# A change to a kernel

A Trainium2 kernel in raw Bass. Each change is traced through the code before it is run; then its result is given, and at the end why.

## The inputs

From the reference program:

~~~python
D_MODEL = 1024
BATCH = 1
SEQ = 256
DEPTH = 2
HEAD_DIM = 64
EPS = 1e-6
SWA_Q_HEADS = 8
SWA_KV_HEADS = 2
SWA_GROUP = SWA_Q_HEADS // SWA_KV_HEADS
WINDOW = 128
BLOCK = 128
SWA_WIDTH = SWA_Q_HEADS * HEAD_DIM
KV_WIDTH = SWA_KV_HEADS * HEAD_DIM
SSM_WIDTH = D_MODEL // 2
SSM_GROUP_CH = 16
SSM_GROUPS = SSM_WIDTH // SSM_GROUP_CH
SSM_STATE = 64
DT_MIN = 0.001
DT_MAX = 0.1
EVEN_IN = SWA_WIDTH + 2 * KV_WIDTH + SSM_WIDTH
EVEN_MIX = SWA_WIDTH + SSM_WIDTH
SB_HEADS = D_MODEL // HEAD_DIM
SB_WIDTH = SB_HEADS * HEAD_DIM
SB_BLOCK = 128
D_FF = -(-8 * D_MODEL // (3 * 256)) * 256
N_EVEN = (DEPTH + 1) // 2
N_ODD = DEPTH // 2
DEPTH_2 = 1
M_HEADS = 4
M_HEAD_DIM = 128
M_WIDTH = M_HEADS * M_HEAD_DIM
CONV_W = 4
CHUNK = 128
A_HEADS = 8
A_HEAD_DIM = 64
A_WIDTH = A_HEADS * A_HEAD_DIM
DIL_PATTERNS = ((128, 1), (512, 4), (2048, 16))
N_BUCKETS = 32
MAX_DISTANCE = 2048
MIX_WIDTH = M_WIDTH + A_WIDTH
IN_COLS = 3 * M_WIDTH + 2 * M_HEADS + 3 * A_WIDTH
PEER_HEADS = 8
def setup_inputs(seed=0):
    out = dict(first_inputs(seed))
    for name, value in second_inputs(seed + 1).items():
        if name != "x":
            out[name + "_2"] = value
    return out
def setup_inputs(seed=0):
    import zlib
    import numpy as np
    out = dict(_drawn_inputs(seed))
    spreads = {}
    factors = {'even_norm': 7.186,
     'q_norm': 8.0,
     'k_norm': 8.0,
     'sinks': 4.777,
     'ssm_a_re': 8.0,
     'ssm_b_re': 3.072,
     'ssm_b_im': 3.118,
     'ssm_c_re': 3.052,
     'ssm_c_im': 3.043,
     'ssm_b_glu': 8.0,
     'odd_norm': 4.078,
     'norm1_g_2': 4.67,
     'conv_b_2': 6.433,
     'ig_b_2': 200.0,
     'mh_norm_g_2': 8.0,
     'skip_m_2': 8.0,
     'qn_g_2': 8.0,
     'kn_g_2': 8.0,
     'norm2_g_2': 8.0,
     'w_query_2': 5.814,
     'sub_keys1_2': 5.986,
     'sub_keys2_2': 5.9,
     'expert_u_2': 6.449,
     'expert_v_2': 5.792}
    for name, (base, spread) in spreads.items():
        noise = np.random.default_rng([zlib.crc32(name.encode()), seed]).standard_normal(out[name].shape)
        drawn = base * np.exp(spread * noise) if base else spread * noise
        out[name] = __import__('jax').numpy.asarray(drawn.astype(out[name].dtype))
    for name, factor in factors.items():
        out[name] = (out[name] * factor).astype(out[name].dtype)
    return out
~~~

## The kernel

This version passes the check below. Parts that the changes do not touch are left out, as marked.

~~~python
from contextlib import ExitStack
import numpy as np
import concourse.bass as bass
from concourse import mybir
P = 128
D = 1024
T = 256
NT = T // P
KC = D // P
RING = 3
UNROLL = 2 * RING
FC = 2816 // P
HD = 64
SG = 16
LC = 4
NB = T // LC
# ... lines 17 to 39 left out
ROUND = 12582912.0
PI_LO = 3.1415925
TURN = 2.0 * PI_LO
NORMS = ["even_norm", "mlp0_norm", "odd_norm", "mlp1_norm", "mix_norm", "peer_norm"]
# ... lines 44 to 57 left out
SMALL = ["x0", "x1", "first", "const", "param", "ssm", "keys", "mix"]
SMALL_N = {"x0": 1, "x1": 1, "first": 1, "const": 1, "param": 1, "ssm": 3, "keys": 1, "mix": 3}
# ... lines 60 to 83 left out
AT = {name: n for n, name in enumerate(STRIPS)}
# ... lines 85 to 87 left out
def _columns(table, widths):
    at = 0
    for name, width in widths:
        table[name] = (at, at + width)
        at += width
    return at
N_CONST = _columns(CONST, [
    ("ident", P), ("eps", 1), ("ones", P), ("head_sel", P), ("all_sel", MH * MH),
    ("neg_tri", P), ("neg_ones", P), ("iota", P),
# ... lines 97 to 99 left out
N_PARAM = _columns(PARAM, [
    ("even_norm", KC), ("mlp0_norm", KC), ("odd_norm", KC), ("mlp1_norm", KC), ("mix_norm", KC),
    ("peer_norm", KC), ("q_norm", 1), ("k_norm", 1), ("sinks", NH), ("a_re", SG), ("a_im", SG),
    ("log_dt", SG), ("ssm_d", 4), ("b_glu", 4), ("conv_w", 16), ("conv_b", 4), ("ig_b", 1),
    ("fg_b", 1), ("mh_norm", MH), ("skip", MH), ("qn", 4), ("kn", 4)])
def build(nc, A, out):
    with ExitStack() as ctx:
        def sb(name, shape, dt=F32):
            return ctx.enter_context(nc.sbuf_tensor(name, shape, dt))
# ... lines 109 to 123 left out
        const = sb("const", [P, N_CONST])
# ... lines 125 to 132 left out
        arena = sb("arena", [P, ARENA])
        ps = ctx.enter_context(nc.psum_tensor("ps", [P, 8, 512], F32))
        def k(name, a=0, b=None):
            lo, hi = CONST[name]
            return const[:, lo + a:(hi if b is None else lo + b)]
        def prm(name, a=0, b=None):
            lo, hi = PARAM[name]
            return param[:, lo + a:(hi if b is None else lo + b)]
        class Lay:
            def __init__(self, at=0):
                self.at = at
            def __call__(self, *shape):
                n = int(np.prod(shape))
# ... lines 146 to 148 left out
                if len(shape) == 2:
                    v = v.rearrange("p (a b) -> p a b", a=shape[0])
                if len(shape) == 3:
                    v = v.rearrange("p (a b c) -> p a b c", a=shape[0], b=shape[1])
# ... lines 153 to 156 left out
        e_u = L(4, LC, NB)
        e_qk = L(5, T)
        e_v = L(NT, P)
        e_B = L(2, 4, P)
        e_BC = L(2, 2, SG * 16).rearrange("p a b (c d) -> p a b c d", d=16)
        e_F = L(2, SG, LC * 32).rearrange("p a b (c d) -> p a b c d", d=32)
        e_xin = Lay(L.at)(2, SG, NB)
        e_E = L(2, LC - 1, 4 * P).rearrange("p a b (c d) -> p a b c d", d=P)
        e_K = L(4, LC - 1, P)
        e_cos = L(SG, NB)
        e_sin = L(SG, NB)
        e_m = L(SG, NB)
        e_sq_at = L.at
        e_sq = L(5, T)
        e_rt = L(5, T)
        e_S = [xn[:, :, :].rearrange("p a b -> p (a b)")[:, 0:12 * P].rearrange("p (a b) -> p a b", a=4),
               Lay(e_sq_at)(4, 3 * P)]
        e_p = L(24, SG)
        e_pw = L(2, LC - 1, SG)
        e_z = L(2, 2, 4 * NB)
        e_zt = L(2, 2, 4 * NB)
        e_h = L(2, 2, 4 * (NB + 1)).rearrange("p a b (c d) -> p a b c d", d=NB + 1)
        e_sm = L(6, 2 * NH)
        e_mark = L.at
        e_X = L(2, LC, SG * 32).rearrange("p a b (c d) -> p a b c d", d=32)
# ... lines 182 to 185 left out
        e_Ec = L(2, LC - 1, SG * 16).rearrange("p a b (c d) -> p a b c d", d=16)
        e_tmp = L(2, SG * 48)
# ... lines 188 to 190 left out
        e_Fc = L(2, SG, LC * 16).rearrange("p a b (c d) -> p a b c d", d=16)
# ... lines 192 to 264 left out
        turns_done = sem("turns_done")
        sines_ready = sem("sines_ready")
# ... lines 267 to 373 left out
        dve_chain = sem("dve_chain")
# ... lines 375 to 377 left out
        class Chain:
            def __init__(self, eng, s):
                self.eng, self.s, self.n = eng, s, 0
            def add(self, ins):
                self.n += 1
                ins.then_inc(self.s, 1)
            def wait(self):
                self.eng.wait_ge(self.s, self.n)
            def link(self, ins):
                self.add(ins)
                self.wait()
# ... lines 389 to 403 left out
        def small_wait(eng, name):
            eng.wait_ge(small_in[SMALL.index(name)], 16 * SMALL_N[name])
        @block.sync
        def _(sp):
# ... lines 408 to 415 left out
            small_load(sp, "ssm", e_rt[0:16, 1:5, :].rearrange("p a b -> p (a b)"), A["head_rows"])
            small_load(sp, "const", const[:, N_FIRST:], A["const"][:, N_FIRST:])
# ... lines 418 to 433 left out
        def _(pe):
# ... lines 435 to 583 left out
            def norm(i):
# ... lines 585 to 588 left out
                for a in range(NT):
                    if i == 0:
                        small_wait(pe, "x%d" % a)
# ... lines 592 to 639 left out
            def head_spread(rows, table, chunks, bank):
                table = table.rearrange("p a b -> p (a b)")
                for n, c in enumerate(chunks):
                    mm = pe.matmul(ps[:, bank + n // 2, (n % 2) * T:(n % 2 + 1) * T],
                                   table[0:16, c * P:(c + 1) * P], rows[0:16, 0, :], start=True, stop=True)
# ... lines 645 to 656 left out
            def even():
# ... lines 658 to 666 left out
                def block_in():
                    pe.wait_ge(in_ready, 2 * (LC - 1))
                    pe.wait_ge(evac, nproj[0])
                    for j in range(4):
                        for part in range(2):
                            for t in range(LC):
                                for q in range(4):
                                    lo, at = 32 * q, (2 * j + part) * NB
                                    m = (e_E[lo:lo + 32, part, LC - 2 - t, j, :] if t < LC - 1
                                         else e_B[lo:lo + 32, part, j, :])
                                    mm = pe.matmul(ps[:, 4 + q, at:at + NB], m, e_u[lo:lo + 32, j, t, :],
# ... lines 678 to 694 left out
                def y_at(j, t, n=1):
                    return ps[:, 4 + j % 2, t * NB:(t + n) * NB]
# ... lines 697 to 707 left out
                def y_state(j):
                    pe.wait_ge(back, j + 1)
                    for t in range(LC):
                        for part in range(2):
                            for q in range(4):
                                last = t == LC - 1
                                mm = pe.matmul(y_at(j, t)[32 * q:32 * q + 32], e_F[:, part, 4 * j + q, 0 if last else t + 1, :],
                                               e_h[:, j % 2, part, q, 1:NB + 1] if last
                                               else e_h[:, j % 2, part, q, 0:NB],
# ... lines 717 to 756 left out
                small_wait(pe, "const")
                small_wait(pe, "ssm")
# ... lines 759 to 770 left out
                head_spread(e_rt, e_rt[:, 1:5, :], range(5), 1)
                proj_fm(("even", "u", 3))
                attention(0, e_qk, EVEN_HEADS)
# ... lines 774 to 878 left out
            def mix():
# ... lines 880 to 902 left out
                small_wait(pe, "mix")
# ... lines 904 to 975 left out
            def peer():
# ... lines 977 to 987 left out
                for s in range(2 * PH):
                    proj_fm(("peer", "q", s), None if s else 5)
                    if s == 1:
                        small_wait(pe, "keys")
# ... lines 992 to 1071 left out
        def _(sc):
            small_load(sc, "first", const[:, 0:N_FIRST], A["const"][:, 0:N_FIRST])
# ... lines 1074 to 1085 left out
            def high_to(n):
                for m in range(split[0], min(n + 1, NS)):
                    high(m)
                split[0] = max(split[0], n + 1)
# ... lines 1090 to 1092 left out
            def norm(i):
                if i == 0:
                    small_wait(sc, "first")
                first = 0 if i == 0 else AT[LASTS[i - 1]] + 1
                ch.add(sc.activation(stat[:, 6:7], k("eps"), ACT.Sqrt))
                if i:
                    high_to(first + 1)
                def parts():
                    for c in range(KC):
                        sc.wait_ge(turned, KC * i + 2 * (c // 2) + 2)
                        sc.activation(hT_hi[:, c, :], norm_at(i, c), ACT.Copy,
                                      scale=prm(NORMS[i], c, c + 1)).then_inc(hT_high, 1)
                for a in range(NT):
# ... lines 1106 to 1109 left out
                    else:
                        small_wait(sc, "x%d" % a)
                    ch.link(sc.activation(xn[:, a, :], x_s[:, a, :], ACT.Square, accum_out=stat[:, a:a + 1]))
                    sc.activation(stat[:, 2 + a:3 + a], stat[:, a:a + 1], ACT.Sqrt, bias=k("eps"),
                                  scale=1.0 / D).then_inc(roots, 1)
# ... lines 1115 to 1120 left out
                if i == 0:
                    high_to(0)
                    small_wait(sc, "param")
                    sc.activation(e_p[:, 0, :], prm("log_dt"), ACT.Exp).then_inc(prm_act, 1)
# ... lines 1125 to 1127 left out
                    sc.activation(e_p[:, 9, :], e_p[:, 6, :], ACT.Sin).then_inc(prm_act, 1)
                    sc.activation(e_p[:, 10, :], e_p[:, 7, :], ACT.Sin).then_inc(prm_act, 1)
                if i not in SCALED_OUT:
                    parts()
                high_to(first + RING - 1)
            def out_of(name, dst, src=None, func=ACT.Copy, width=T, **kw):
                high_to(AT[name] + RING - 1)
# ... lines 1135 to 1138 left out
            def out_of_pair(name, g, dst):
                high_to(AT[name + (2 * g + 1,)] + RING - 1)
                sc.wait_ge(strip_done, AT[name + (2 * g + 1,)] + 1)
                b = 4 + nproj[0] % 2
                nproj[0] += 1
                for a in range(NT):
                    ins = sc.activation(dst[:, a, g * T:(g + 1) * T], ps[:, b, a * T:(a + 1) * T], ACT.Copy,
                                        scale=stat[:, 4 + a:5 + a])
                ins.then_inc(evac, 1)
            def even():
                def in_wide_of(part):
                    sc.wait_ge(in_pow, part + 1)
                    for g in range(2):
                        rows, cols = slice(g * HD, (g + 1) * HD), slice(16 * g, 16 * g + 16)
                        sc.activation(e_X[rows, part, 1:LC, :, cols], e_Ec[rows, part],
                                      ACT.Copy).then_inc(in_wide, 1)
                def out_wide_of(part):
                    sc.wait_ge(out_pow, part + 1)
                    for g in range(2):
                        rows = slice(g * HD, (g + 1) * HD)
                        sc.activation(e_F[rows, part, :, :, 16 * g:16 * g + 16], e_Fc[rows, part],
                                      ACT.Copy).then_inc(out_ready, 1)
                def out_and_square(name, c):
                    high_to(AT[name] + RING - 1)
                    sc.wait_ge(strip_done, AT[name] + 1)
                    b = 4 + nproj[0] % 2
                    nproj[0] += 1
                    ch.add(sc.activation(e_qk[:, c, :], ps[:, b, 0:T], ACT.Copy))
                    sc.activation(e_sq[:, c, :], ps[:, b, 0:T], ACT.Square).then_inc(evac, 1)
                def out_u(j):
                    out_of(("even", "u", j), e_u[:, j],
                           lambda b: ps[:, b, 0:T].rearrange("p (b s) -> p s b", s=LC))
                def exps(g):
                    sc.wait_ge(shifted, g + 1)
                    two = e_sm[:, 2, :].rearrange("p (a h) -> p a h", a=2)[:, :, 4 * g:4 * g + 4]
                    sc.activation(two, two, ACT.Exp).then_inc(exp_done, 1)
                    for n in range(4):
                        s = e_S[g][:, n, :]
                        for part, at in ((s[:, 0:P], 4 * g + n), (s[:, P:3 * P], NH + 4 * g + n)):
                            sc.activation(part, part, ACT.Exp, bias=e_sm[:, 4, at:at + 1],
                                          accum_out=e_sm[:, 1, at:at + 1]).then_inc(exp_done, 1)
                out_and_square(("even", "k", 0), 4)
                for j in range(3):
                    out_and_square(("even", "q", j), j)
                small_wait(sc, "ssm")
                sc.wait_ge(zeroed, 5)
                for g in range(2):
                    rows, cols = slice(g * HD, (g + 1) * HD), slice(16 * g, 16 * g + 16)
                    for part in range(2):
                        sc.activation(e_X[rows, part, 0, :, cols], e_BC[rows, 0, part],
                                      ACT.Copy).then_inc(in_wide, 1)
                out_and_square(("even", "q", 3), 3)
                in_wide_of(0)
                out_of(("even", "v", 0), e_zt[:, 0, 0, :])
                in_wide_of(1)
                high_to(AT[("even", "u", 2)])
                sc.wait_ge(sq_summed, 1)
                sc.activation(e_rt[0:16, 0, :], ps[0:16, 1, 0:T], ACT.Sqrt, bias=k("eps")[0:16],
                              scale=1.0 / HD).then_inc(rt_ready, 1)
                out_u(0)
                sc.wait_ge(v_turned, 1)
                sc.activation(e_v.rearrange("p a b -> p (a b)"), ps[:, 2, 0:T], ACT.Copy).then_inc(v_out, 1)
                out_u(1)
                for n in range(2 * (LC - 1)):
# ... lines 1203 to 1216 stand in the diff
                high_to(AT[("even", "out", 2)])
                def normalise(g):
                    sc.wait_ge(prob_scale, g + 1)
                    for n in range(4):
                        s = e_S[g][:, n, :]
                        for part, at in ((s[:, 0:P], 4 * g + n), (s[:, P:3 * P], NH + 4 * g + n)):
                            ins = sc.activation(part, part, ACT.Copy, scale=e_sm[:, 3, at:at + 1])
                    ins.then_inc(probs, 1)
                def turned_out(ns):
                    for n in ns:
                        sc.wait_ge(pT_done, n + 1)
                        sc.activation(e_PT[:, n, :], ps[:, n % 4, 0:3 * P], ACT.Copy).then_inc(pT_out, 1)
                exps(0)
                normalise(0)
                sc.wait_ge(x_done, 1)
                for q in range(4):
                    sc.activation(e_xin.rearrange("p a (j q) b -> p q j a b", q=4)[:, q],
                                  ps[:, 4 + q, :].rearrange("p (j a b) -> p j a b", j=4, a=2),
                                  ACT.Copy).then_inc(x_out, 1)
                sc.wait_ge(lag_done, 1)
                for q in range(4):
                    rows = slice(32 * q, 32 * q + 32)
                    sc.activation(e_K[rows, :, :, rows].rearrange("p a b c -> p (a b) c"),
                                  ps[rows, 0, 0:384].rearrange("p (a b) -> p a b", b=32),
                                  ACT.Copy).then_inc(lag_ready, 1)
                exps(1)
                turned_out(range(4))
                normalise(1)
                turned_out(range(4, NH))
                for j in range(4):
                    sc.wait_ge(pv_done, j // 2 * 2 + 2)
                    sc.activation(hT_hi[:, EVEN_SLOTS[j], :], ps[:, 6 + j // 2, (j % 2) * T:(j % 2 + 1) * T],
                                  ACT.Copy).then_inc(mix_high, 1)
                for j in range(4):
                    if j == 1:
                        high_to(AT[("even", "out", 3)])
                    if j == 2:
                        high_to(AT[("even", "out", 4)])
                    sc.wait_ge(y_sum, j + 1)
                    sc.activation(e_y[:, j, :], e_y[:, j, :], ACT.Gelu_apprx_tanh).then_inc(y_gelu, 1)
                    sc.wait_ge(y_gelu, j + 1)
                    sc.activation(hT_hi[:, j, :], e_y[:, j, :], ACT.Copy).then_inc(y_high, 1)
                sc.activation(stat[:, 7:8], k("eps"), ACT.Sigmoid)
                def sigmoid(c):
                    if c % 2 == 0:
                        sc.wait_ge(strip_done, AT[("even", "glu", c // 2)] + 1)
                    sc.activation(e_sq[:, c, :], ps[:, 6 + c // 2, (c % 2) * T:(c % 2 + 1) * T], ACT.Sigmoid,
                                  bias=prm("b_glu", c, c + 1)).then_inc(glu_sig, 1)
                def gated(c):
                    sc.wait_ge(glu_out, c + 1)
                    mix_split(0, e_mixT, [4 + c], EVEN_SLOTS)
                sigmoid(0)
                sigmoid(1)
                gated(0)
                sigmoid(2)
                gated(1)
                sigmoid(3)
                gated(2)
                high_to(AT[("even", "out", 5)])
                gated(3)
                high_to(AT[("even", "out", 7)])
            def mlp(n, name):
# ... lines 1279 to 1283 left out
                high_to(base + 3)
# ... lines 1285 to 1293 left out
                high_to(at + 2)
                silu(at, FC - 1)
                high_to(at + 3)
            def odd():
                high_to(AT[("odd", "v", 7)] + RING - 1)
                sc.wait_ge(diag_ready, 2 * NT + NT)
                for a in range(NT):
# ... lines 1301 to 1304 left out
                    for b in range(2):
                        sc.activation(o_v[:, a, 512 * b:512 * b + 512], ps[:, VALUE_BANKS[2 * a + b], :], ACT.Copy,
                                      scale=stat[:, 4 + a:5 + a]).then_inc(evac, 1)
                nproj[0] += 4
                def softplus(j):
# ... lines 1310 to 1313 left out
                    ch.link(sc.activation(o_t, o_t, ACT.Exp, scale=-1.0))
# ... lines 1315 to 1321 left out
                for j in range(8):
                    high_to(AT[("odd", "k", j)] + RING - 1)
# ... lines 1324 to 1327 left out
                high_to(AT[("odd", "out", 2)])
# ... lines 1329 to 1333 left out
                high_to(AT[("odd", "out", 3)])
                weights(7)
                high_to(AT[("odd", "out", 5)])
                sc.wait_ge(ov_out, 8)
                mix_split(1, o_mixT, [7])
                high_to(AT[("odd", "out", 7)])
            def mix():
                r = m_row[0:MH]
                def gates_in():
                    high_to(AT[("mix", "if", 0)] + RING - 1)
# ... lines 1344 to 1346 left out
                    ch.add(sc.activation(r[:, 0, :], r[:, 0, :], ACT.Identity, bias=prm("ig_b")[0:MH]))
                    ch.link(sc.activation(r[:, 1, :], m_row[FG_AT:FG_AT + MH, 1, :], ACT.Identity,
                                          bias=prm("fg_b")[FG_AT:FG_AT + MH]))
                    ch.link(sc.activation(r[:, 2, :], r[:, 1, :], ACT.Abs))
                    ch.add(sc.activation(r[:, 2, :], r[:, 2, :], ACT.Exp, scale=-1.0))
                def gates_log():
                    ch.wait()
                    sc.activation(r[:, 2, :], r[:, 2, :], ACT.Ln, bias=1.0).then_inc(gate_act, 1)
                def out_and_square(name, c):
                    high_to(AT[name] + RING - 1)
# ... lines 1357 to 1373 left out
                small_wait(sc, "mix")
# ... lines 1375 to 1382 left out
                high_to(AT[("mix", "ka", 1)] + RING)
# ... lines 1384 to 1387 left out
                sc.activation(r[:, 0, :], r[:, 5, :], ACT.Exp, scale=-2.0).then_inc(em_out, 1)
# ... lines 1389 to 1392 left out
                high_to(AT[("mix", "u", 1)] + RING - 1)
# ... lines 1394 to 1397 left out
                high_to(AT[("mix", "u", 3)] + RING - 1)
# ... lines 1399 to 1403 left out
                high_to(AT[("mix", "vm", 3)] + 1)
# ... lines 1405 to 1408 left out
                for h in range(MH):
                    sc.wait_ge(qkm_done, h + 1)
                    ch.add(sc.activation(m_qm[:, h, :], ps[:, h, 0:T], ACT.Copy))
                    sc.activation(m_km[:, h, :], ps[:, h, T:2 * T], ACT.Copy,
                                  scale=P ** -0.5).then_inc(qkm_out, 1)
                exps(2)
                exps(3)
                high_to(AT[("mix", "z", 0)] + RING - 1)
                exps(4)
                exps(5)
                high_to(AT[("mix", "z", 1)] + RING - 1)
# ... lines 1420 to 1422 left out
                high_to(AT[("mix", "z", 3)] + RING - 1)
# ... lines 1424 to 1433 left out
                high_to(AT[("mix", "va", 3)] + 1)
# ... lines 1435 to 1441 left out
                high_to(AT[("mix", "out", 2)])
# ... lines 1443 to 1449 left out
                high_to(AT[("mix", "out", 7)])
            def peer():
# ... lines 1452 to 1470 left out
                high_to(base + RING - 2)
# ... lines 1472 to 1534 left out
        def _(ve):
            ch = Chain(ve, dve_chain)
            def tt(o, a, b, op):
                return ve.tensor_tensor(o, a, b, op)
            def low(n, i=None):
                ve.wait_ge(high_ready, n + 1 if i is None else UNROLL * i + (n + 1))
                tt(w_lo[:, n % RING, :], ring[:, n % RING, :], w_hi[:, n % RING, :].bitcast(F32),
                   ALU.subtract).then_inc(low_ready, 1)
            def mix_split(i, mixT, ns=range(KC), order=range(KC), slots=range(KC)):
                for n in ns:
                    j = order[n]
                    ve.wait_ge(mix_high, KC * i + n + 1)
                    tt(hT_lo[:, slots[j], :], mixT[:, j, :], hT_hi[:, slots[j], :].bitcast(F32),
                       ALU.subtract).then_inc(mix_low, 1)
# ... lines 1549 to 1557 left out
            def norm(i):
                if i:
                    residual(i)
                else:
                    small_wait(ve, "first")
                def parts():
                    for c in range(KC):
                        ve.wait_ge(hT_high, KC * i + 2 * (c // 2) + 2)
                        ve.scalar_tensor_tensor(out=hT_lo[:, c, :], in0=norm_at(i, c),
                                                scalar=prm(NORMS[i], c, c + 1),
                                                in1=hT_hi[:, c, :].bitcast(F32), op0=ALU.mult,
                                                op1=ALU.subtract).then_inc(hT_low, 1)
# ... lines 1570 to 1576 left out
                if i == 0:
                    low(0)
                    small_wait(ve, "param")
# ... lines 1580 to 1587 left out
            def decay_angles():
                p = lambda n: e_p[:, n, :]
                ve.wait_ge(prm_act, 1)
                ch.add(tt(p(2), prm("a_im"), p(0), ALU.mult))
                tt(p(1), prm("a_re"), p(0), ALU.mult).then_inc(prm_dve, 1)
                ve.wait_ge(prm_dve, 1)
                ch.link(ve.tensor_scalar(p(4), p(2), INV_2PI, None, ALU.mult))
                ch.link(ve.tensor_scalar(p(4), p(4), ROUND, None, ALU.add))
                ch.link(ve.tensor_scalar(p(4), p(4), -ROUND, None, ALU.add))
# ... lines 1597 to 1600 left out
                ch.link(ve.tensor_scalar(p(8), p(7), TWO_PI / 2, -TWO_PI, ALU.is_gt, ALU.mult))
                ch.link(tt(p(7), p(7), p(8), ALU.add))
                ve.tensor_scalar(p(7), p(7), PI_LO, -PI_LO, ALU.min, ALU.max).then_inc(prm_dve, 1)
                ch.add(tt(p(15), prm("a_re"), prm("a_re"), ALU.mult))
                ch.link(tt(p(16), prm("a_im"), prm("a_im"), ALU.mult))
# ... lines 1606 to 1608 left out
                ch.link(ve.tensor_scalar(p(20), p(19), ROUND, None, ALU.add))
                ch.link(ve.tensor_scalar(p(20), p(20), -ROUND, None, ALU.add))
                ch.add(tt(p(19), p(19), p(20), ALU.subtract))
            def bc(a, axis, shape):
                return a.unsqueeze(axis).broadcast_to(shape)
            def invert(n, rows, scaled=False):
                ve.wait_ge(rt_ready, n)
                ins = ve.reciprocal(rows, rows)
                if scaled:
                    ch.link(ins)
                    ins = tt(rows, rows, scale_row[0:16], ALU.mult)
                ins.then_inc(rs_ready, 1)
# ... lines 1621 to 1625 left out
            def head_norm(t, qk, gains, bank):
                ve.wait_ge(rt_wide, t)
                for n, (c, g) in enumerate(gains):
                    ins = ve.scalar_tensor_tensor(out=qk[:, c, :], in0=qk[:, c, :], scalar=g,
                                                  in1=ps[:, bank + n // 2, (n % 2) * T:(n % 2 + 1) * T],
                                                  op0=ALU.mult, op1=ALU.mult)
                ins.then_inc(rt_used, 1)
            def even():
                for n in range(1, RING):
                    low(n)
                small_wait(ve, "ssm")
                p = lambda n: e_p[:, n, :]
                ve.wait_ge(prm_act, 4)
                l1, l2, l3 = ((e_pw[:, 0, n, :], e_pw[:, 1, n, :]) for n in range(LC - 1))
                ch.add(tt(l1[0], p(3), p(10), ALU.mult))
                ch.add(tt(l1[1], p(3), p(9), ALU.mult))
                ch.add(tt(p(21), p(3), p(3), ALU.mult))
                low(3)
                ch.wait()
                ch.add(ve.tensor_scalar(p(17), l1[0], -1.0, None, ALU.add))
                ch.add(tt(p(16), l1[1], prm("a_im"), ALU.mult))
                ch.add(tt(p(14), l1[1], prm("a_re"), ALU.mult))
                ch.add(tt(l2[0], l1[0], l1[0], ALU.mult))
                ch.add(tt(p(4), l1[1], l1[1], ALU.mult))
                ch.add(tt(p(5), l1[0], l1[1], ALU.mult))
                tt(p(21), p(21), p(21), ALU.mult).then_inc(decay4, 1)
                ch.wait()
                ch.add(tt(p(13), p(17), prm("a_re"), ALU.mult))
                ch.add(tt(p(18), p(17), prm("a_im"), ALU.mult))
                ch.add(tt(l2[0], l2[0], p(4), ALU.subtract))
                ch.link(ve.tensor_scalar(l2[1], p(5), 2.0, None, ALU.mult))
                ch.add(tt(p(13), p(13), p(16), ALU.add))
                ch.add(tt(p(14), p(14), p(18), ALU.subtract))
                ch.add(tt(p(4), l2[0], l1[0], ALU.mult))
                ch.add(tt(p(5), l2[1], l1[1], ALU.mult))
                ch.add(tt(p(6), l2[0], l1[1], ALU.mult))
                ch.link(tt(p(7), l2[1], l1[0], ALU.mult))
                ch.add(tt(l3[0], p(4), p(5), ALU.subtract))
                ch.add(tt(l3[1], p(6), p(7), ALU.add))
                ch.add(tt(p(13), p(13), p(15), ALU.mult))
                ch.link(tt(p(14), p(14), p(15), ALU.mult))
                low(4)
                shape = [P, SG, LC - 1, 16]
                by_chunk = lambda a: a.rearrange("p k c d -> p c k d")
                wide = lambda a: bc(a, 2, shape)
                power = lambda part: e_pw[:, part].rearrange("p k c -> p c k").unsqueeze(3).broadcast_to(shape)
                tmp = [e_tmp[:, n, :].rearrange("p (a b c) -> p a b c", a=SG, b=LC - 1) for n in range(2)]
                br, bi, cr, ci = (e_BC[:, n // 2, n % 2] for n in range(4))
                er, ei = by_chunk(e_Ec[:, 0]), by_chunk(e_Ec[:, 1])
                ch.add(tt(er, wide(br), power(0), ALU.mult))
                ch.link(tt(tmp[0], wide(bi), power(1), ALU.mult))
                ch.add(tt(ei, wide(bi), power(0), ALU.mult))
                tt(er, er, tmp[0], ALU.subtract).then_inc(in_pow, 1)
                low(5)
                ch.link(tt(tmp[1], wide(br), power(1), ALU.mult))
                tt(ei, ei, tmp[1], ALU.add).then_inc(in_pow, 1)
                wr, wi = (bc(p(n), 2, [P, SG, 16]) for n in (13, 14))
                c0, c1 = e_Fc[:, 0, :, 0, :], e_Fc[:, 1, :, 0, :]
                t0, t1 = (tmp[n].rearrange("p a b c -> p (a b c)")[:, 0:T].rearrange(
                    "p (a b) -> p a b", a=SG) for n in range(2))
                ve.wait_ge(in_pow, 2)
                ch.add(tt(c0, cr, wr, ALU.mult))
                ch.add(tt(t0, ci, wi, ALU.mult))
                ch.add(tt(c1, cr, wi, ALU.mult))
                ch.link(tt(t1, ci, wr, ALU.mult))
# ... lines 1691 to 1717 stand in the diff
                        ve.scalar_tensor_tensor(out=e_S[g][:, n, :], in0=ps[:, n, 0:3 * P], scalar=HD ** -0.5,
                                                in1=k("window_mask"), op0=ALU.mult,
                                                op1=ALU.add).then_inc(score_out, 1)
                    ve.wait_ge(score_out, 4 * g + 4)
                    two = lambda i: e_sm[:, i, :].rearrange("p (a h) -> p a h", a=2)[:, :, 4 * g:4 * g + 4]
                    for part, (lo, hi) in enumerate(((0, P), (P, 3 * P))):
                        ch.add(ve.tensor_reduce(two(0)[:, part, :], e_S[g][:, :, lo:hi], AX, ALU.max))
                        if g and part == 0:
                            scale_of(0)
                    ch.wait()
                    sinks = bc(prm("sinks", 4 * g, 4 * g + 4), 1, [P, 2, 4])
                    ch.link(tt(two(0), two(0), sinks, ALU.max))
                    ch.link(tt(two(2), sinks, two(0), ALU.subtract))
                    ve.tensor_scalar(two(4), two(0), -1.0, None, ALU.mult).then_inc(shifted, 1)
                def scale_of(g):
                    ve.wait_ge(exp_done, 9 * (g + 1))
# ... lines 1734 to 1743 stand in the diff
                def ssm(j):
                    if j == 0:
                        ve.wait_ge(sines_ready, 2)
                        ve.wait_ge(x_out, 4)
                    else:
                        ch.wait()
                        ve.wait_ge(back, j)
                    if j >= 2:
                        ve.wait_ge(y_done, j - 1)
                    rows = slice(4 * j, 4 * j + 4)
                    both = [P, 2, 4 * NB]
                    cos, sin, m = (a[:, rows, :].rearrange("p a b -> p (a b)") for a in (e_cos, e_sin, e_m))
                    x = e_xin[:, :, rows, :].rearrange("p a c b -> p a (c b)")
                    z, zt = e_z[:, j % 2], e_zt
                    turn0, turn1 = zt[:, 0], zt[:, 1]
                    ch.add(tt(turn0, x, bc(cos, 1, both), ALU.mult))
                    ch.link(tt(turn1, x, bc(sin, 1, both), ALU.mult))
                    ch.add(tt(z[:, 0, :], turn0[:, 0, :], turn1[:, 1, :], ALU.add))
                    ch.link(tt(z[:, 1, :], turn0[:, 1, :], turn1[:, 0, :], ALU.subtract))
                    if j == 0:
                        ve.wait_ge(decay_rows, 1)
                        ve.wait_ge(zeroed, 5)
                    ch.add(ve.tensor_tensor_scan(z[:, 0, :], m, z[:, 0, :], 0.0, ALU.mult, ALU.add))
                    ch.link(ve.tensor_tensor_scan(z[:, 1, :], m, z[:, 1, :], 0.0, ALU.mult, ALU.add))
                    if j == 0:
                        scale_of(1)
                    ch.add(tt(turn0, z, bc(cos, 1, both), ALU.mult))
                    ch.link(tt(turn1, z, bc(sin, 1, both), ALU.mult))
                    h = e_h[:, j % 2]
                    four = lambda a: a.rearrange("p (a b) -> p a b", a=4)
                    ch.add(tt(h[:, 0, :, 1:], four(turn0[:, 0, :]), four(turn1[:, 1, :]), ALU.subtract))
                    tt(h[:, 1, :, 1:], four(turn0[:, 1, :]), four(turn1[:, 0, :]), ALU.add).then_inc(back, 1)
                def y(j):
                    ve.wait_ge(y_done, j + 1)
                    ve.scalar_tensor_tensor(out=e_y[:, j, :], in0=e_u[:, j].rearrange("p s b -> p (s b)"),
                                            scalar=prm("ssm_d", j, j + 1), in1=ps[:, 4 + j % 2, 0:T],
                                            op0=ALU.mult, op1=ALU.add).then_inc(y_sum, 1)
                def y_rest(j):
                    ve.wait_ge(y_high, j + 1)
                    tt(hT_lo[:, j, :], e_y[:, j, :], hT_hi[:, j, :].bitcast(F32),
                       ALU.subtract).then_inc(y_low, 1)
                ssm(0)
                low(11)
                ssm(1)
                y(0)
                for j in range(4):
                    ve.wait_ge(mix_high, j // 2 * 2 + 2)
                    tt(hT_lo[:, EVEN_SLOTS[j], :], ps[:, 6 + j // 2, (j % 2) * T:(j % 2 + 1) * T],
                       hT_hi[:, EVEN_SLOTS[j], :].bitcast(F32), ALU.subtract).then_inc(mix_low, 1)
                low(12)
                ssm(2)
                y(1)
                y_rest(0)
                low(AT[("even", "out", 3)])
                ssm(3)
                low(AT[("even", "glu", 0)])
                y(2)
                y(3)
                y_rest(1)
                low(AT[("even", "glu", 1)])
                y_rest(2)
                y_rest(3)
# ... lines 1806 to 1824 left out
            def mlp(n, name):
                base = AT[(name, "gate", 0)]
                def scaled(part, bank):
                    return tt(f_wide[:, part], ps[:, bank, :].rearrange("p (s t) -> p s t", s=2),
                              bc(scale_row, 1, [P, 2, T]), ALU.mult)
# ... lines 1830 to 1834 left out
                def combine(strip, c, i=None):
# ... lines 1836 to 1847 left out
                    tt(a_lo[:, c % 2, :], f_act[:, c % 2, :], a_hi[:, c % 2, :].bitcast(F32),
                       ALU.subtract).then_inc(ff_ready, 1)
# ... lines 1850 to 1868 left out
            def odd():
# ... lines 1870 to 1886 left out
                def softplus(j):
# ... lines 1888 to 1894 left out
                    ch.link(tt(diagonal(sp), diagonal(sp),
                               diagonal(bc(o_before, 1, [P, 2, 3 * P])), ALU.mult))
# ... lines 1897 to 1900 left out
                    tt(o_sp_lo, sp, o_sp_hi.bitcast(F32),
                       ALU.subtract).then_inc(sp_low, 1)
                def weights(j):
# ... lines 1904 to 1906 left out
                    tt(o_w0[:, slots(j), :], bank_pair(j), bc(k("strict_mask"), 1, [P, 2, 3 * P]),
# ... lines 1908 to 1922 left out
                ch.link(ve.tensor_scalar(o_before, k("strict_mask"), -1.0, None, ALU.is_gt))
# ... lines 1924 to 1957 left out
            def mix():
# ... lines 1959 to 1969 left out
                small_wait(ve, "mix")
                ch.add(tt(m_bias, m_bias, bc(k("dilated_mask", P, 3 * P), 1, [P, NH, T]), ALU.add))
# ... lines 1972 to 1977 left out
                ch.wait()
# ... lines 1979 to 1982 left out
                ch.link(ve.scalar_tensor_tensor(out=r[:, 1, :], in0=r[:, 1, :], scalar=0.0, in1=r[:, 2, :],
                                                op0=ALU.min, op1=ALU.subtract))
# ... lines 1985 to 1987 left out
                ch.wait()
                ch.link(tt(r[:, 3, :], r[:, 0, :], r[:, 6, :], ALU.subtract))
# ... lines 1990 to 2007 left out
                def conv(j):
                    ve.wait_ge(evac, GATE_EVAC + 9 + j + 1)
                    cw = lambda i: prm("conv_w", 4 * j + i, 4 * j + i + 1)
                    o = m_cv[:, j, :]
                    ch.link(ve.tensor_scalar(o, m_up[:, j, 0:T], cw(0), prm("conv_b", j, j + 1),
# ... lines 2013 to 2024 left out
                invert(2, m_rt[0:16, 0, :], True)
# ... lines 2026 to 2033 left out
                for c in range(8):
                    ins = ve.scalar_tensor_tensor(out=m_qk[:, c, :], in0=m_qk[:, c, :],
                                                  scalar=prm("qn", c, c + 1) if c < 4 else prm("kn", c - 4, c - 3),
# ... lines 2037 to 2042 left out
                ch.wait()
# ... lines 2044 to 2055 left out
                ch.wait()
# ... lines 2057 to 2069 left out
                for s, at, w in parts:
                    ins = tt(s, s, bc(m_sm[:, 3, at:at + NH], 2, [P, NH, w]), ALU.mult)
# ... lines 2072 to 2078 left out
                for h in range(MH):
                    ch.add(ve.scalar_tensor_tensor(out=m_cs[:, h, :], in0=m_cT[:, h, :], scalar=prm("skip", h, h + 1),
# ... lines 2081 to 2083 left out
                for h in range(MH):
                    ins = ve.scalar_tensor_tensor(out=m_hm[:, h, :], in0=ps[:, 6 + h // 2, (h % 2) * T:(h % 2 + 1) * T],
                                                  scalar=prm("mh_norm", h, h + 1), in1=m_sz[:, h, :],
# ... lines 2087 to 2098 left out
                invert(3, r[:, 9, :])
# ... lines 2100 to 2105 left out
                ch.wait()
# ... lines 2107 to 2115 left out
                for j in range(4):
                    ve.wait_ge(mix_high, 2 * KC + 4 + j // 2 * 2 + 2)
                    tt(hT_lo[:, 4 + j, :], ps[:, 4 + j // 2, (j % 2) * T:(j % 2 + 1) * T],
                       hT_hi[:, 4 + j, :].bitcast(F32), ALU.subtract).then_inc(mix_low, 1)
# ... lines 2120 to 2122 left out
            def peer():
# ... lines 2124 to 2130 left out
                for s in range(2 * PH):
# ... lines 2132 to 2134 left out
                    if s % 2:
                        h = s // 2
                        for a in range(NT):
                            ch.link(tt(r_c[:, a, :].rearrange("p (a b) -> p a b", a=TOPK),
                                       bc(r_v[:, a, s - 1, :], 2, [P, TOPK, TOPK]),
                                       bc(r_v[:, a, s, :], 1, [P, TOPK, TOPK]), ALU.add))
# ... lines 2141 to 2144 left out
                tt(g, vc, vc[:, :, 0:1].broadcast_to([P, n, TOPK]), ALU.subtract).then_inc(route_dve, 1)
# ... lines 2146 to 2153 left out
                def beside(ins):
# ... lines 2155 to 2158 left out
                    ch.wait()
# ... lines 2160 to 2162 left out
                iota16 = k("iota", 0, TOPK).unsqueeze(1).unsqueeze(1).broadcast_to(big)
# ... lines 2164 to 2176 left out
                ch.link(tt(g, g, bc(s, 2, [P, n, TOPK]), ALU.mult))
                ve.tensor_copy(xn[:, 0, 0:3 * T], r_e.rearrange("p a b -> p (a b)")).then_inc(route_ready, 1)
                ve.wait_ge(eT_done, 1)
                ch.add(ve.tensor_copy(iota_b[:, :], k("iota")))
                for half in range(2):
                    ch.add(ve.tensor_copy(iota_half[:, half],
                                          bc(k("iota", HALF * half, HALF * (half + 1)), 1, [P, 2, HALF])))
                ve.tensor_copy(key_at.rearrange("p n t d -> p (n t) d"),
                               bc(ps[:, 6, :], 2, [P, 2 * T, 2])).then_inc(gate_free, 1)
                pair = [P, T, 2]
                ch.link(ve.tensor_scalar(gate2[:, :, 0, :], bc(ps[:, 7, 0:T], 2, pair), GATE_UP, None, ALU.mult))
                ve.scalar_tensor_tensor(out=gate_rest[:, :], in0=ps[:, 7, 0:T], scalar=GATE_UP,
                                        in1=gate2[:, :, 0, 0], op0=ALU.mult,
                                        op1=ALU.subtract).then_inc(gate_free, 1)
                ve.wait_ge(gate_free, 2)
                ch.link(ve.tensor_copy(gate2[:, :, 1, :], bc(gate_rest[:, :], 2, pair)))
                def one_hot(half, g, i=None):
# ... lines 2194 to 2196 left out
                    tt(rows.rearrange("p (t c d) -> p t c d", t=4, d=2),
                       bc(iota_half[:, half].rearrange("p s (c d) -> p (s c) d", d=2), 1, first),
                       bc(key_at[:, 0, tok, :], 2, first), ALU.is_equal).then_inc(first_ready, 1)
                    tt(oh_second[:, g % 3].rearrange("p (t c d) -> p t c d", t=4, d=2),
                       bc(iota_b[:, :].rearrange("p (c d) -> p c d", d=2), 1, second),
                       bc(key_at[:, 1, tok, :], 2, second), ALU.is_equal)
# ... lines 2203 to 2205 left out
                    tt(rows, rows, bc(gate2[:, tok, :, :].rearrange("p t s d -> p (t s) d"), 2, gate),
# ... lines 2207 to 2220 left out
                def act_low(e, i=None):
# ... lines 2222 to 2224 left out
                    tt(a_lo[:, e % 2, :], src, a_hi[:, e % 2, :].bitcast(F32),
                       ALU.subtract).then_inc(ff_ready, 1)
# ... lines 2227 to 2300 left out
        def _(po):
            ch = Chain(po, pool_chain)
            def low(n, i=None):
                po.wait_ge(high_ready, n + 1 if i is None else UNROLL * i + (n + 1))
                po.tensor_tensor(w_lo[:, n % RING, :], ring[:, n % RING, :],
                                 w_hi[:, n % RING, :].bitcast(F32), ALU.subtract).then_inc(low_ready, 1)
# ... lines 2307 to 2346 left out
def _constants():
    c = np.zeros((P, N_CONST), np.float32)
    def put(name, v):
        c[:v.shape[0], CONST[name][0]:CONST[name][1]] = v
# ... lines 2351 to 2357 left out
    put("iota", np.broadcast_to(j, (P, P)))
# ... lines 2359 to 2375 left out
def _layout(v):
    f = {n: np.asarray(a) for n, a in v.items()}
    strips = np.empty((NS, P, D), np.float32)
    def cols(w, at, rows=D):
        w = w[:, at]
        return w.reshape(rows // P, P, w.shape[1]).transpose(1, 0, 2).reshape(P, -1)
# ... lines 2382 to 2430 left out
    def prm(name, w):
        param[:w.shape[0], PARAM[name][0]:PARAM[name][1]] = w
    chunks = lambda a: a.reshape(-1, P).T
    for name, a in (("even_norm", f["even_norm"][0]), ("mlp0_norm", f["ffn_norm"][0]),
# ... lines 2435 to 2442 left out
        prm(name, chunks(a))
    prm("q_norm", np.tile(f["q_norm"][0], 2)[:, None])
    prm("k_norm", np.tile(f["k_norm"][0], 2)[:, None])
    order = [n // 2 + 4 * (n % 2) for n in range(NH)]
    prm("sinks", np.broadcast_to(f["sinks"][0][order], (P, NH)))
    prm("conv_w", f["conv_w_2"][0].reshape(4, 4, P).transpose(2, 1, 0).reshape(P, 16))
    prm("ig_b", f["ig_b_2"][0][:, None])
    param[FG_AT:FG_AT + MH, PARAM["fg_b"][0]] = f["fg_b_2"][0]
    ssm_b = np.zeros((4, 2, 16, 2, 4, 2, HD), np.float32)
    ssm_bc = np.zeros((2, HD, 2, 2, SG, 16), np.float32)
    for part, (b, c) in enumerate((("ssm_b_re", "ssm_c_re"), ("ssm_b_im", "ssm_c_im"))):
        bb = f[b][0].reshape(4, 4, 2, HD, 16)
        cc = f[c][0].reshape(SG, 2, 16, HD)
        for g in range(2):
            ssm_b[:, g, :, part, :, g, :] = bb[:, :, g].transpose(1, 3, 0, 2)
            ssm_bc[g, :, 0, part] = bb.reshape(SG, 2, HD, 16)[:, g].transpose(1, 0, 2)
# ... lines 2459 to 2464 left out
    return {"strips": strips, "const": _constants(), "param": param, "ssm_b": ssm_b.reshape(P, D),
            "ssm_bc": ssm_bc.reshape(P, D), "head_rows": head_rows, "keys": keys.reshape(P, 2 * D), "wqk": wqk.reshape(P, D),
            "rel": np.ascontiguousarray(rel).reshape(P, NH * T), "x": f["x"]}
def kernel(**inputs):
# ... lines 2469 to 2473 left out
    A = {n[3:]: nc.dram_tensor(n, a.shape, F32, kind="ExternalInput").ap() for n, a in arrays.items()}
# ... lines 2475 to 2477 left out
~~~

## The check

Each version is built for the chip and then run in the instruction-level simulator with its race detector on. The run must end, and the outputs must be finite and agree with the reference within bounds. A version can fail by a data race, a semaphore race, a deadlock, NaN or inf, wrong values, a read of memory that it has not written, or a refusal by the build. The simulator fills memory that was never written with NaN and refuses most reads of bytes that still belong to an earlier tile. The race detector takes semaphore waits and drains, with what follows from them, as order. Queue order serves between TensorE's matmuls and transposes, except in the row-tile case below; on another engine it does not order a compute instruction's write after an earlier compute instruction's read, whatever the distance. It also counts as data races, when nothing orders them, two engines on one PSUM bank and 32-partition quadrant, reads included; two matmuls from different row tiles of one tiling mode into one bank and quadrant; and two Pool instructions in which different Q7 cores both read or both write the same 16 partitions, the cores being counted from each operand's start partition. A wait on an engine's compute instruction covers its earlier compute instructions. Most reads of SBUF or PSUM bytes last written under another tensor's name are refused, padding included.

## Change 1, to the kernel above

~~~diff
--- before.py
+++ after.py
@@ -1203,14 +1203,14 @@
                     sc.wait_ge(in_turned, n + 1)
                     sc.activation(e_E[:, n // (LC - 1), n % (LC - 1)].rearrange("p a b -> p (a b)"),
                                   ps[:, in_bank(n), :], ACT.Copy).then_inc(in_ready, 1)
+                high_to(AT[("even", "u", 2)] + RING - 1)
+                sc.wait_ge(turns_done, 1)
+                for table in (e_sin, e_cos):
+                    sc.activation(table, table, ACT.Sin, scale=TURN).then_inc(sines_ready, 1)
                 out_u(2)
                 sc.wait_ge(decay4, 1)
                 sc.activation(e_m[:, :, 1:], e_p[:, 21, :].unsqueeze(2).broadcast_to([P, SG, NB - 1]),
                               ACT.Copy).then_inc(decay_rows, 1)
-                high_to(AT[("even", "u", 3)] + 1)
-                sc.wait_ge(turns_done, 1)
-                for table in (e_sin, e_cos):
-                    sc.activation(table, table, ACT.Sin, scale=TURN).then_inc(sines_ready, 1)
                 out_u(3)
                 out_wide_of(0)
                 out_wide_of(1)
@@ -1691,27 +1691,30 @@
                 ch.add(tt(c0, c0, t0, ALU.subtract))
                 ch.link(ve.scalar_tensor_tensor(out=c1, in0=c1, scalar=-1.0, in1=t1, op0=ALU.mult, op1=ALU.subtract))
                 low(6)
+                whole = e_tmp.rearrange("p a b -> p (a b)")[:, 0:SG * NB].rearrange("p (a b) -> p a b", a=SG)
+                steps = [P, SG, NB]
+                small_wait(ve, "const")
+                ch.link(tt(e_sin, bc(p(19), 2, steps), bc(k("iota", 0, NB), 1, steps), ALU.mult))
+                ch.link(ve.tensor_scalar(whole, e_sin, ROUND, None, ALU.add))
+                ch.link(ve.tensor_scalar(whole, whole, -ROUND, None, ALU.add))
+                ch.add(tt(e_sin, e_sin, whole, ALU.subtract))
+                low(7)
+                invert(1, e_rt[0:16, 0, :])
+                ch.link(ve.tensor_scalar(whole, e_sin, 0.25, -1.0, ALU.is_gt, ALU.mult))
+                ve.scalar_tensor_tensor(out=e_cos, in0=e_sin, scalar=0.25, in1=whole, op0=ALU.add,
+                                        op1=ALU.add).then_inc(turns_done, 1)
+                low(8)
+                ve.wait_ge(turns_done, 1)
                 f0, f1 = e_Fc[:, 0, :, 1:LC, :], e_Fc[:, 1, :, 1:LC, :]
                 ch.add(tt(f0, wide(c0), power(0), ALU.mult))
                 ch.link(tt(tmp[0], wide(c1), power(1), ALU.mult))
                 ch.add(tt(f1, wide(c1), power(0), ALU.mult))
                 tt(f0, f0, tmp[0], ALU.add).then_inc(out_pow, 1)
-                low(7)
-                invert(1, e_rt[0:16, 0, :])
+                low(9)
+                head_norm(1, e_qk, [(c, prm("q_norm")) for c in range(4)] + [(4, prm("k_norm"))], 1)
                 ch.link(tt(tmp[1], wide(c0), power(1), ALU.mult))
                 tt(f1, f1, tmp[1], ALU.subtract).then_inc(out_pow, 1)
                 ve.wait_ge(out_pow, 2)
-                low(8)
-                def turns():
-                    shape = [P, SG, NB]
-                    whole = e_tmp.rearrange("p a b -> p (a b)")[:, 0:SG * NB].rearrange("p (a b) -> p a b", a=SG)
-                    ch.link(tt(e_sin, bc(p(19), 2, shape), bc(k("iota", 0, NB), 1, shape), ALU.mult))
-                    ch.link(ve.tensor_scalar(whole, e_sin, ROUND, None, ALU.add))
-                    ch.link(ve.tensor_scalar(whole, whole, -ROUND, None, ALU.add))
-                    ch.link(tt(e_sin, e_sin, whole, ALU.subtract))
-                    ch.link(ve.tensor_scalar(whole, e_sin, 0.25, -1.0, ALU.is_gt, ALU.mult))
-                    ve.scalar_tensor_tensor(out=e_cos, in0=e_sin, scalar=0.25, in1=whole, op0=ALU.add,
-                                            op1=ALU.add).then_inc(turns_done, 1)
                 def scores_in(g):
                     for n in range(4):
                         ve.wait_ge(score_done, 4 * g + n + 1)
@@ -1734,10 +1737,6 @@
                     two = lambda i: e_sm[:, i, :].rearrange("p (a h) -> p a h", a=2)[:, :, 4 * g:4 * g + 4]
                     ch.link(tt(two(1), two(1), two(2), ALU.add))
                     ve.reciprocal(two(3), two(1)).then_inc(prob_scale, 1)
-                small_wait(ve, "const")
-                turns()
-                low(9)
-                head_norm(1, e_qk, [(c, prm("q_norm")) for c in range(4)] + [(4, prm("k_norm"))], 1)
                 scores_in(0)
                 scores_in(1)
                 low(10)
~~~

### Trace

1. The diff in order.
   - ACT, first part: the `Sin` of `e_sin` and `e_cos` (wait `turns_done`, inc `sines_ready`) moves ahead of `out_u(2)`, behind `high_to(AT[("even","u",2)] + RING - 1)`.
   - ACT, second part: the old copy after `decay_rows` goes, with its `high_to(AT[("even","u",3)] + 1)`.
   - DVE, first part: the body of `turns()` is inlined after `low(6)`, using `whole` in `e_tmp`, `e_sin`, `e_cos`, `p(19)` and `iota`. `low(7)` and `invert(1, ...)` sit inside it. The subtract changes from `ch.link` to `ch.add`.
   - DVE, second part: the `f0`/`f1` work follows a wait on `turns_done`, with `low(8)`, `low(9)` and `head_norm` spread through it.
   - DVE, third part: the old `small_wait(ve, "const")`, `turns()`, `low(9)` and `head_norm` before `scores_in(0)` go.

2. ACT order and deadlock. Can the new early `turns_done` wait close a cycle? DVE reaches the increment after `low(6)`, the const load, `low(7)` and `invert(1)`. `low(7)` waits `high_ready` 8. ACT issued those splits earlier: `high_to(AT[("even","u",2)])` precedes the `rt_ready` sqrt. `invert(1)` waits `rt_ready` 1, which ACT increments before `out_u(0)`. The new `high_to` reaches u2 + 2 = u3 + 1, the same index as the removed call. Nothing that DVE needs before `turns_done` is issued on ACT after the wait. The printed lines close no cycle.

3. `sines_ready`. Two increments remain, one per table, and `ssm(0)` waits 2. The in-place `Sin` overwrites `e_sin`, which DVE reads last in the `scalar_tensor_tensor` that writes `e_cos`. That instruction carries `turns_done`, so its read is finished and `e_cos` is written before ACT starts. This closes.

4. Where `whole` lies. `e_tmp = L(2, SG * 48)` is 2 x 768 = 1536 floats. `whole` takes 16 x 64 = 1024 of them: all of `tmp[0]` and the first 256 of `tmp[1]`. Earlier users are `t0` and `t1`, read by the last two instructions that form `c0` and `c1`. The second of those is a `ch.link`, which waits for the whole chain. The `er` and `ei` reads of `tmp` are covered by `ve.wait_ge(in_pow, 2)`. The first write of `whole` is therefore clean.

5. First trips of the inlined block, with N the chain count after the `c1` link. The `e_sin` product is a link, so N+1 is waited. `whole = e_sin + ROUND` is a link, N+2. `whole - ROUND` is a link, N+3. Then `ch.add(tt(e_sin, e_sin, whole, ALU.subtract))` makes the count N+4, with no wait. It reads all 1024 floats of `whole` and writes `e_sin`.

6. What stands between that subtract and the next use? `low(7)` waits `high_ready` and writes `w_lo` slot 7 % 3 = 1, with an increment of `low_ready`. `invert(1, ...)` waits `rt_ready` and runs a reciprocal on `e_rt`, with `scaled=False`, so it makes no `ch.link`. Then comes `ch.link(ve.tensor_scalar(whole, e_sin, 0.25, -1.0, ALU.is_gt, ALU.mult))`. Its wait for N+5 comes after the instruction is issued, since `link` does `add` and then `wait`. No `dve_chain` wait lies between the subtract and this instruction.

7. Two conflicts follow on one engine. The `is_gt` instruction reads `e_sin`, which the subtract writes, and it writes `whole`, which the subtract reads. Does distance help? The check states that queue order off TensorE does not order a write after an earlier read at any distance. For the read after write, the Trainium skill's VectorE page says the DRAIN does not make a same-engine read-after-write safe. It also reports that one intervening DVE op removed the stale read on silicon; the detector, however, takes waits and drains as order.

8. Can the two intervening waits imply the subtract through another engine?
   - `high_ready` 8 is ACT's split of strip 7, which `low(7)` itself must follow. Nothing printed makes it depend on a DVE instruction after `low(6)`.
   - `rt_ready` 1 follows `sc.wait_ge(sq_summed, 1)` on ACT. It would cover the subtract only if TensorE had consumed `low(7)`'s output before `sq_summed`, since `low(7)` is the first increment that DVE makes after the subtract.
   - The sum of squares needs `e_sq` for `k` and the four `q` strips, which are evacuated before `v`. ACT takes the root before it evacuates `u` 0.
   - The TensorE lines that place `sq_summed` are left out. By the data it needs, it does not need the strip that `low(7)` prepares. No printed line orders the pair.

9. The rest of the block. The `is_gt` link waits N+5, so the `e_cos` instruction is clean. `ve.wait_ge(turns_done, 1)` precedes the reuse of `tmp[0]` by `f0`, which closes the return of that memory. `f0` and `f1` keep their links, and `out_pow` counts 1 then 2 as before.

10. `head_norm` now sits between the two halves of `f1`. It waits `rt_wide` 1, which follows TensorE's `head_spread` and therefore the `rs_ready` increment of `invert(1)`. `head_spread` is printed ahead of `proj_fm(("even", "u", 3))`. `low(8)` and `low(9)` are both issued before `head_norm`, so the TensorE work up to that point has its low parts. `out_wide_of(1)` on ACT merely comes later. No cycle shows.

11. Operands and sources. `bc(p(19), 2, steps)` and `bc(k("iota", 0, NB), 1, steps)` are the shapes of the removed function. `small_wait(ve, "const")` precedes the `iota` read, and `p(19)` was formed in `decay_angles` with many chain waits since. `e_sin` and `e_cos` have their own `L` ranges before `e_mark`. No unwritten read appears.

12. Weighing. ACT's move, `turns_done`, `tmp` reuse and `head_norm` close. The open place is the unlinked `e_sin` subtract followed by `is_gt`, which overwrites `whole` and reads `e_sin` with no wait on the subtract. An order check would meet it whatever the timing, before any value could go wrong. The only escape is an unseen TensorE order in which `sq_summed` follows the strip of `low(7)`. The forecast is a data race on `whole` and `e_sin`.

Verdict before the run: it fails with a data race (chance of passing: 17 in 100).

### Result

The version failed with a data race.

~~~text
RaceCondition: Single-core race (core 0)
READ(arena) without proper synchronization with prior op WRITE(arena) which is DVE instruction #79, but this READ is only synchronized with DVE instructions through #78.
Prior Instruction I-7526 : DVE TensorTensor wait:S[dve_chain]>=56 out=[dt.float32@arena_set+14336:[[32768, 128], [1, 1024]]] in=[dt.float32@arena_set+14336:[[32768, 128], [1, 1024]], dt.float32@arena_set+28240:[[32768, 128], [1, 1024]]] op=AluOpType.subtract  update:S[dve_chain]++1
Current Instruction I-7531 : DVE TensorScalarPtr out=[dt.float32@arena_set+28240:[[32768, 128], [1, 1024]]] in=[dt.float32@arena_set+14336:[[32768, 128], [1, 1024]], 0.25, -1] op0=AluOpType.is_gt reverse0=False op1=AluOpType.mult reverse1=False apply_transpose=False is_tensor_scalar_addr=False is_scalar_tensor_tensor=False is_tensor_tensor_scan=False negate_second_output=False  update:S[dve_chain]++1
~~~

## Trying a fix

Steps 6 and 7 found this. The prior instruction, DVE #79, waits `dve_chain` 56 and makes increment 57: it is the unlinked `e_sin` subtract at +14336. The `is_gt` instruction reads +14336 and overwrites `whole` at +28240, synchronized only through #78. A wait must cover 57.

~~~diff
--- before.py
+++ after.py
@@ -1701,4 +1701,5 @@
                 low(7)
                 invert(1, e_rt[0:16, 0, :])
+                ch.wait()
                 ch.link(ve.tensor_scalar(whole, e_sin, 0.25, -1.0, ALU.is_gt, ALU.mult))
                 ve.scalar_tensor_tensor(out=e_cos, in0=e_sin, scalar=0.25, in1=whole, op0=ALU.add,
~~~

The added wait asks for the subtract's own increment, 57, before `is_gt` reads `e_sin` or overwrites `whole`, so both conflicts close. It sits behind `low(7)` and `invert(1, ...)`, which keeps the interleaving. No count changes, and the increment is already issued, so no cycle is added. The later `turns_done` and chain waits cover the reuse of `e_tmp`. The remaining risk is a fault in the moved `head_norm` or the early `Sin`, through left-out TensorE lines. Chance of passing: 88 in 100.

The patched version passed the check.

The run confirms that a chain wait before `is_gt` clears the check; the patched version was not run on a chip. The patch cures the fault: one wait orders both the read of `e_sin` and the overwrite of `whole`. It keeps `low(7)` and `invert(1, ...)` behind the unlinked subtract, so the overlap that the change wanted remains and nothing of it is given up. The moved `head_norm` and early `Sin` passed too.

## Why change 1 failed

The check takes semaphore waits and drains as order, and queue order off TensorE is not enough. In the kernel before the change, the subtract's own `ch.link` protected both its result and its input.

The Trainium skill agrees that DRAIN does not make a same-engine read-after-write safe. Harm on a chip is unclear: the skill reports that one intervening DVE op removed the stale read, and here two stand between.

The trace in hindsight. Steps 5 to 7 decided it, and they hold. Step 1 misplaces `low(8)`, which stands before the `turns_done` wait and not within the `f0`/`f1` work. Step 8 rested partly on left-out TensorE lines for the place of `sq_summed`; the message settles that doubt, since the detector found no order through another engine. The write of `whole`, which the message does not report, is ordered in the patched version by the same wait. The trace's closing of the ACT move and of `head_norm` fits the patched version, which keeps both.

To carry over. When a linked instruction becomes an unlinked one so that other work can fill the gap, check that a wait or an explicit drain that covers it still precedes the next read or write of its output and the next write over its inputs; waits belonging to the filler need not cover it.
